# A change to a kernel

A Trainium2 kernel in raw Bass. Each change is traced through the code before it is run; then its result is given, and at the end why.

## The inputs

From the reference program:

~~~python
D_MODEL = 1024
BATCH = 1
SEQ = 512
DEPTH = 2
MIX_WIDTH = D_MODEL
POOL_WIDTH = MIX_WIDTH // 4
POOL_WINDOWS = (2, 4, 8, 16)
POOL_GROUPS = len(POOL_WINDOWS)
POOL_GROUP_DIM = POOL_WIDTH // POOL_GROUPS
HEAD_DIM = 64
ATTN_WIDTH = MIX_WIDTH - POOL_WIDTH
N_HEADS = ATTN_WIDTH // HEAD_DIM
DILATED_PATTERNS = ((128, 1), (512, 4), (2048, 16))
ROPE_THETA = 500000.0
ROPE_DIM = HEAD_DIM // 4
D_FF = 2816
IN_PROJ_WIDTH = POOL_WIDTH + 3 * ATTN_WIDTH
NORM_EPS = 1e-6
MASK_VALUE = -1e30
DEPTH_2 = 1
D_MIX = D_MODEL
D_A = D_MIX // 2
D_B = D_MIX - D_A
H_A = D_A // HEAD_DIM
H_B = D_B // HEAD_DIM
N_KV = 2
GQA = H_B // N_KV
D_KV = N_KV * HEAD_DIM
CHUNK = 128
CMP_BLOCK = 32
CMP_STRIDE = 16
CMP_HIDDEN = 256
SEL_BLOCK = 64
N_SELECT = 16
WINDOW = 512
Q_BLOCK = 128
N_GATES = 3
D_IN = 2 * D_A + D_B + 6 * D_KV + N_GATES * H_B
D_FF_2 = int(math.ceil(8 * D_MODEL / 3 / 256)) * 256
EPS = 1e-6
NEG = -1e30
FORCE = 1e4
_first_inputs = second_inputs
def setup_inputs(seed=0):
    out = dict(first_inputs(seed))
    for name, value in second_inputs(seed + 1).items():
        if name != "x":
            out[name + "_2"] = value
    return out
def setup_inputs(seed=0):
    import zlib
    import numpy as np
    out = dict(_drawn_inputs(seed))
    spreads = {}
    factors = {}
    for name, (base, spread) in spreads.items():
        noise = np.random.default_rng([zlib.crc32(name.encode()), seed]).standard_normal(out[name].shape)
        drawn = base * np.exp(spread * noise) if base else spread * noise
        out[name] = __import__('jax').numpy.asarray(drawn.astype(out[name].dtype))
    for name, factor in factors.items():
        out[name] = (out[name] * factor).astype(out[name].dtype)
    return out
~~~

## The kernel

This version passes the check below. Parts that the changes do not touch are left out, as marked.

~~~python
from contextlib import ExitStack
import numpy as np
import concourse.bass as bass
from concourse import mybir
F32 = mybir.dt.float32
F32R = mybir.dt.float32r
I32 = mybir.dt.int32
ALU = mybir.AluOpType
ACT = mybir.ActivationFunctionType
P = 128
T = 512
D = 1024
KT = D // P
# ... lines 14 to 17 left out
HD = 64
EPS = 1e-6
SCALE = HD ** -0.5
NEG = -1e30
POOL_W = 256
PAIRS = 6
# ... lines 24 to 26 left out
STEPS = PAIRS * 8
# ... lines 28 to 31 left out
NCMP = (T - 32) // 16 + 1
# ... lines 33 to 42 left out
ORDER2 = [12, 13, 4, 5, 6, 7, 0, 1, 2, 3, 14, 16, 15, 17, 8, 9, 10, 11]
HEAD_ORDER = np.r_[0:8, 16:40, 8:16, 40:64]
ROPE_READS = 5
LAG2 = 3
def down_bank(m):
    return 4 + m % 4
TILES2 = (3, 0, 2, 1)
def shape_constants():
    p = np.arange(P)[:, None]
    c = np.arange(T + 384)[None, :]
    d = c - 384 - p
    count = (np.abs(d) <= 64) * 1 + ((d % 4 == 0) & (np.abs(d) <= 256)) + (d % 16 == 0)
    band = np.where(count > 0, np.log(np.maximum(count, 1)) / SCALE, NEG)
    tri = np.where(c[:, :T] - 384 <= p, 0.0, NEG)
    tq = (np.arange(NQ)[None, :, None] * P + np.arange(P)[:, None, None])
    seen = (16 * np.arange(NCMP)[None, None, :] + 31) <= tq
    pos = np.arange(T)
    inv = np.zeros((P, 2, T))
    for g, w in enumerate(WINDOWS):
        lo = np.maximum(pos - w // 2, 0)
        hi = np.minimum(pos + w - 1 - w // 2, T - 1)
        inv[64 * (g % 2):64 * (g % 2) + 64, g // 2, :] = 1.0 / (hi - lo + 1)
    dim = np.tile(HEAD_ORDER, 2)
# ... lines 66 to 72 stand in the diff
    return {k: np.ascontiguousarray(v.astype(np.float32)) for k, v in out.items()}
def build(nc, d):
    ctx = ExitStack()
    with ctx:
        def sem(name):
            return ctx.enter_context(nc.semaphore(name))
        def sb(name, shape, dt=F32, at=ctx):
            return at.enter_context(nc.sbuf_tensor(name, shape, dt))
        parts = ExitStack()
        xh = sb("xh", [P, KT, T], F32R, at=parts)
        xl = sb("xl", [P, KT, T], F32R, at=parts)
        parts.close()
        sc2 = sb("sc2", [P, 4, 2, T])
        pt2 = sb("pt2", [P, 2, 2, T])
        vst = sb("vst", [P, 2, NQ, HD])
        parts_rest = sb("parts_rest", [P, 3, T])
        x = sb("x", [P, KT, T])
        raw = sb("raw", [P, 2, 2, 8 * P])
        wh = sb("wh", [P, 2, 8, P], F32R)
        wl = sb("wl", [P, 2, 8, P], F32R)
        sq = sb("sq", [P, 4, T])
        rstd = sb("rstd", [P, T])
        ident = sb("ident", [P, P])
# ... lines 96 to 101 left out
        room = sb("room", [P, 24])
        block1 = ExitStack()
        cos = sb("cos", [P, T], at=block1)
        sin = sb("sin", [P, T], at=block1)
        band = sb("band", [P, T + 384], at=block1)
        invcount = sb("invcount", [P, 2, T], at=block1)
        poolw = sb("poolw", [P, DEPTH, 2, HD], at=block1)
        mix1 = ExitStack()
        on = sb("on", [P, T], at=mix1)
        cosr = sb("cosr", [P, T], at=mix1)
        sinr = sb("sinr", [P, T], at=mix1)
        mh1 = sb("mh1", [P, KT, T], F32R, at=mix1)
        ml1 = sb("ml1", [P, KT, T], F32R, at=mix1)
        vraw = sb("vraw", [P, T], at=mix1)
        qk = sb("qk", [P, 2, T], at=mix1)
        qs = sb("qs", [P, 2, 2, T], F32R, at=mix1)
        ks = sb("ks", [P, 2, 2, T], F32R, at=mix1)
        kl = sb("kl", [P, 2, 2, T], F32R, at=mix1)
        vtok = sb("vtok", [P, 2, NQ, P], at=mix1)
        sc = sb("sc", [P, 3, T], at=mix1)
        pt = sb("pt", [P, 4, T], at=mix1)
        recb = sb("recb", [P, 8, HD], at=mix1)
        ropet = sb("ropet", [P, 2, T], at=mix1)
# ... lines 125 to 132 stand in the diff
        ffn = ExitStack()
        acth = sb("acth", [P, FT, T], F32R, at=ffn)
        actl = sb("actl", [P, FT, T], F32R, at=ffn)
        gn = sb("gn", [P, 2, T], at=ffn)
        un = sb("un", [P, 2, T], at=ffn)
        ffn.close()
        block1.close()
        mix2 = ExitStack()
        gu = sb("gu", [P, 4, T], at=mix2)
        bsb = sb("bsb", [P, 4, P], at=mix2)
        causal = sb("causal", [P, P], at=mix2)
        tri = sb("tri", [P, T], at=mix2)
        w2k = sb("w2k", [P, 2, P], at=mix2)
        w2v = sb("w2v", [P, 2, HD], at=mix2)
        kdup = sb("kdup", [P, 2, NKV, T], at=mix2)
        vall = sb("vall", [P, 2, NQ, P], at=mix2)
        qall = sb("qall", [P, 4, T], at=mix2)
        oall = sb("oall", [P, 4, T], at=mix2)
        vcall = sb("vcall", [P, NKV, HD], at=mix2)
        rstd2 = sb("rstd2", [P, T], at=mix2)
        wg = sb("wg", [P, KT, NGATE], at=mix2)
        wgh = sb("wgh", [P, KT, NGATE], F32R, at=mix2)
        wgl = sb("wgl", [P, KT, NGATE], F32R, at=mix2)
# ... lines 156 to 225 left out
        both_means = sem("both_means")
        root_done = sem("root_done")
        rstd_done = sem("rstd_done")
        gain12_set = sem("gain12_set")
        gu_evac = sem("gu_evac")
        silu_done = sem("silu_done")
        act_part = sem("act_part")
        act_done = sem("act_done")
        acc_done = sem("acc_done")
        trig = sem("trig")
        trig_act = sem("trig_act")
        tables_done = sem("tables_done")
        pool_step = sem("pool_step")
        pool_evac = sem("pool_evac")
        proj_read = sem("proj_read")
        qk_hi = sem("qk_hi")
        qk_lo = sem("qk_lo")
        v_evac = sem("v_evac")
        rope_a = sem("rope_a")
        rope_done = sem("rope_done")
        vt_done = sem("vt_done")
        vtok_done = sem("vtok_done")
# ... lines 248 to 254 stand in the diff
        num_done = sem("num_done")
        on_done = sem("on_done")
        zeroed = sem("zeroed")
        ot_done = sem("ot_done")
        tr_done = sem("tr_done")
        pte_done = sem("pte_done")
        pv_done = sem("pv_done")
        poolmm_done = sem("poolmm_done")
        out_turn = sem("out_turn")
        pe_turn = sem("pe_turn")
        mh_done = sem("mh_done")
        ml_done = sem("ml_done")
        evac2 = sem("evac2")
        half2 = sem("half2")
        gelu_in = sem("gelu_in")
        gelu_done = sem("gelu_done")
        sq2_done = sem("sq2_done")
        ss2_done = sem("ss2_done")
        mean2 = sem("mean2")
        root2 = sem("root2")
        rstd2_done = sem("rstd2_done")
        wg_part = sem("wg_part")
# ... lines 277 to 333 left out
        def _(sp):
            def load_pair(pair, e, first):
                if not first:
                    sp.wait_ge(split_done, pair * 2 - 2)
                sp.dma_start(raw[:, e, :, :], d["stream"][pair]).then_inc(raw_in[e], 16)
# ... lines 339 to 346 left out
            for dst, name in ((wst, "ws_2"), (causal, "c_causal"), (tri, "c_tri"), (cmpbias, "c_cmpbias"),
                              (cmpseen, "c_cmpseen"), (wg, "wg_2"), (gateb, "gate_b_2"), (vec2, "vec_2"),
                              (poscol, "pos_2"), (w2v, "w2v_2")):
                sp.dma_start(dst[tuple([slice(None)] * len(dst.shape))], d[name]).then_inc(const2_in, 16)
# ... lines 351 to 369 left out
        def _(pool):
            def split_units(i):
                for e in range(2):
                    for h in range(2):
# ... lines 374 to 382 left out
                        nc.gpsimd.tensor_tensor(wl[:, h, :, :], src, wh[:, h, :, :].bitcast(F32),
                                                ALU.subtract).then_inc(split_done, 1)
            with pool.Fori(0, DEPTH) as l:
                with pool.Fori(0, U_FFN // 4 + 1) as i:
                    split_units(l * (U_LAYER // 4) + i)
                nc.gpsimd.memset(kl[:, :, :, :].bitcast(F32), 0.0).then_inc(zeroed, 1)
# ... lines 389 to 395 left out
        def _(pe):
# ... lines 397 to 433 left out
            def unit_blocks(u, slot, bank, ks, hi=xh, lo=xl):
                for k in ks:
# ... lines 436 to 438 left out
                if ks[-1] == KT - 1:
# ... lines 440 to 452 left out
                        unit, k = divmod(m * FT + f, KT)
                        if m == 0:
                            pe.wait_ge(act_done, f + 1 + n * FT)
                        if k == 0:
                            pe.wait_ge(split_done, unit + 1 + (u0 + 2 * FT))
                        mm = split_product(B[down_bank(m)][:, :], unit % 2, k, acth[:, f, :], actl[:, f, :],
                                           f == 0, f == FT - 1)
                        if k == KT - 1:
                            mm.then_inc(unit_used, 1)
                        elif f == FT - 1:
                            mm.then_inc(acc_done, 1)
            def mixer1(l):
                u0 = l * U_LAYER + U_FFN
                first_units(l * 3 + 1, u0, B[0:2], lambda: sum_of_sums(l * 3 + 1, B[7]))
                unit_blocks(u0 + 2, 0, B[6], range(KT))
                for n, bank in ((3, B[3]), (4, B[4])):
                    unit_blocks(u0 + n, n % 2, bank, range(KT))
                def fill(j, work, count):
                    slot = (1 + j) % 2
                    for n, k in [work.pop(0) for _ in range(count)]:
                        if k == 0:
                            pe.wait_ge(proj_read, l * U_PROJ + (2 if j == 0 and n < 2 else j * 3 + (4 + n)))
                        unit_blocks(u0 + (5 + j * 3 + n), (slot + n) % 2, B[(slot + n) % 2], [k])
# ... lines 476 to 483 stand in the diff
                    nc.tensor.matmul(o[:, :], qs[:, e, a, i:i + P], kl[:, e, a, :], start=False, stop=True)\
                        .then_inc(s_done, 1)
                def value_turn(j):
                    pe.wait_ge(v_evac, l * PAIRS + (j + 1))
                    pe.wait_ge(on_done, l * PAIRS + (j + 1))
                    for kt in range(NQ):
                        tr = nc.tensor.transpose(B[6][:, kt * P:(kt + 1) * P], vraw[:, kt * P:(kt + 1) * P], ident[:, :])
                    tr.then_inc(vt_done, 1)
                def turn(g):
                    pe.wait_ge(exp_done, l * STEPS + (g + 1))
                    pe.wait_ge(pte_done, l * STEPS + (g + 1))
                    for kt in range(NQ):
                        tr = nc.tensor.transpose(B[(3, 4)[g % 2]][:, kt * P:(kt + 1) * P],
                                                 sc[:, g % 3, kt * P:(kt + 1) * P], ident[:, :])
                    tr.then_inc(tr_done, 1)
                def values(h):
                    j, half = h // 2, h % 2
                    if half == 0:
                        pe.wait_ge(vtok_done, l * PAIRS + (j + 1))
                        pe.wait_ge(num_done, l * PAIRS + (j + 1))
                    pe.wait_ge(pte_done, l * STEPS + (4 * h + 6))
                    q = 2 * P * half
                    for kt in range(NQ):
                        for a in range(2):
                            r = slice(HD * a, HD * (a + 1))
# ... lines 509 to 528 left out
                    for s in range(8):
                        g = 8 * j + s
                        if s == 0 and work:
                            fill(j, work, FILL[s])
                        scores(g)
                        if s > 0 and work:
                            fill(j, work, FILL[s])
                        if s == 1:
                            value_turn(j)
                        if g == 2:
                            pe.wait_ge(proj_read, l * U_PROJ + 5)
                        if g >= 2:
                            turn(g - 2)
                        if s == 2 and j > 0:
                            values(2 * j - 1)
                        if s == 3 and j > 0:
                            reciprocal_rows(j - 1)
                        if s == 6:
                            values(2 * j)
                        if j == PAIRS - 1 and s in (4, 5):
                            pooled_map(s - 4)
                turn(STEPS - 2)
                turn(STEPS - 1)
# ... lines 552 to 565 stand in the diff
                feed_forward(l * 2, l * 3, l * 3, l * U_LAYER)
                mixer1(l)
                feed_forward(l * 2 + 1, l * 3 + 2, l * 3 + 2, l * U_LAYER + (U_FFN + U_PROJ + U_OUT))
            u0 = U_BLOCK2
            pe.wait_ge(x_done, 6 * 8 + 6)
            def both_sums():
                sum_of_sums(7, B[0])
                sum_of_sums(7, B[1], cos)
            first_units(6, u0, B[4:6], both_sums)
            def gate_products():
                pe.wait_ge(wg_done, 1)
                for k in range(KT):
                    o = B[0][0:NGATE, :]
                    nc.tensor.matmul(o, wgh[:, k, :], xh[:, k, :], start=(k == 0), stop=False)
                    nc.tensor.matmul(o, wgh[:, k, :], xl[:, k, :], start=False, stop=False)
                    mm = nc.tensor.matmul(o, wgl[:, k, :], xh[:, k, :], start=False, stop=(k == KT - 1))
                mm.then_inc(gate_mm, 1)
            def gate_turn():
                pe.wait_ge(gate_b, 1)
                pe.wait_ge(cmp_done, 3)
                for i in range(NQ):
                    tr = nc.tensor.transpose(B[0][:, NGATE * i:NGATE * (i + 1)], qall[0:NGATE, 0, i * P:(i + 1) * P],
                                             ident[0:NGATE, 0:NGATE])
# ... lines 589 to 749 left out
        def _(act):
# ... lines 751 to 754 left out
            act.nop().then_inc(pte2_done, 2)
            act.nop().then_inc(cpt_done, 1)
            def squares(at, src, scale=1.0):
                act.wait_ge(sq_used, at + 1)
                nc.scalar.activation(square_place(at), src, ACT.Square, scale=scale).then_inc(sq_done, 1)
            def root(prep, of=rstd):
                act.wait_ge(mean_done, prep + 1)
                nc.scalar.activation(of[:, :], of[:, :], ACT.Sqrt).then_inc(root_done, 1)
            def prepare(prep, gains_of):
                scaled_parts(prep, gains_of)
                root(prep)
            def scaled_parts(prep, gains_of):
                for m in range(KT):
                    act.wait_ge(x_done, prep * 8 + (m + 1))
                    nc.scalar.activation(xh[:, m, :], x[:, m, :], ACT.Identity, scale=gains_of(m))\
                        .then_inc(xh_done, 1)
                    squares(prep * 8 + m, x[:, m, :])
            def feed_forward(n):
                with act.Fori(0, FT // 2) as i:
                    for e in range(2):
                        act.wait_ge(gu_evac, i * 4 + (n * 2 * FT + (2 * e + 1)))
                        nc.scalar.activation(gn[:, e, :], gn[:, e, :], ACT.Silu).then_inc(silu_done, 1)
            def high_q(pair, e):
# ... lines 778 to 793 stand in the diff
                    act.wait_ge(pv_done, l * HALVES + (h + 1))
                    nc.scalar.activation(turned(h)[:, 4 * a:4 * a + 4, P * i:P * (i + 1)],
                                         B[(3, 4)[g % 2]][:, :].rearrange("p (k n) -> p k n", k=NQ), ACT.Copy)\
                        .then_inc(pte_done, 1)
                def spread_reciprocals(j):
                    act.wait_ge(rec_done, l * PAIRS + (j + 1))
                    nc.scalar.activation(recb[:, :, :], srec[:, :].rearrange("p (c a) -> p c a", a=1)
                                         .to_broadcast([P, 8, HD]), ACT.Copy).then_inc(rb_done, 1)
                def numerators(j):
                    act.wait_ge(pv_done, l * HALVES + (2 * j + 4))
                    nc.scalar.activation(on[:, :], B[7][:, :], ACT.Copy).then_inc(num_done, 1)
                def high_output(j):
                    act.wait_ge(on_done, l * PAIRS + (j + 3))
                    nc.scalar.activation(mh1[:, 2 + j, :], on[:, :], ACT.Copy).then_inc(mh_done, 1)
                for j in range(PAIRS):
                    e, more = j % 2, j < PAIRS - 1
                    for s in range(8):
# ... lines 811 to 819 stand in the diff
                            act.wait_ge(vt_done, l * PAIRS + (j + 1))
                            nc.scalar.activation(vtok[:, e, :, :], B[6][:, :].rearrange("p (k n) -> p k n", k=NQ),
                                                 ACT.Copy).then_inc(vtok_done, 1)
                        if s == 3 and j > 0:
                            numerators(j - 1)
                        if s == 4 and more:
                            high_q(l * PAIRS + (j + 1), 1 - e)
# ... lines 827 to 833 stand in the diff
                            nc.scalar.activation(mh1[:, t, :], B[t][:, :], ACT.Identity,
                                                 scale=poolscale[:, l, t:t + 1]).then_inc(mh_done, 1)
                copy_turn(STEPS - 2)
                copy_turn(STEPS - 1)
                spread_reciprocals(PAIRS - 1)
                numerators(PAIRS - 1)
                high_output(PAIRS - 1)
            def angles():
                act.wait_ge(trig, 4)
                nc.scalar.activation(sin[:, :], sin[:, :], ACT.Sin).then_inc(trig_act, 1)
                act.wait_ge(trig, 7)
                nc.scalar.activation(cos[:, :], cos[:, :], ACT.Sin).then_inc(trig_act, 1)
            act.wait_ge(gains_in, 16)
            for l in range(DEPTH):
                scaled_parts(l * 3, lambda m: gains[:, l, 0, m:m + 1])
                if l == 0:
                    for dst, name in ((ident, "c_ident"), (gains2, "gains2"), (band, "c_band"),
                                      (invcount, "c_invcount"), (poolw, "poolw"), (poolscale, "poolscale")):
                        act.dma_start(dst[tuple([slice(None)] * len(dst.shape))], d[name]).then_inc(const_in, 16)
                    act.dma_start(sin[:, :].bitcast(I32), d["positions"].to_broadcast([P, T])).then_inc(pos_in, 16)
                    act.dma_start(ropecol[:, :], d["c_rope"]).then_inc(pos_in, 16)
                root(l * 3)
                feed_forward(l * 2)
# ... lines 857 to 863 left out
            for m in range(KT):
                act.wait_ge(x_done, 6 * 8 + (m + 1))
                nc.scalar.activation(xh[:, m, :], x[:, m, :], ACT.Identity, scale=gain12[:, m:m + 1])\
# ... lines 867 to 881 left out
            def hidden_copy(which, bank):
                act.wait_ge(hid_tr, which + 1)
                nc.scalar.activation(hid[:, which, :, :],
                                     bank[:, CH:CH + 2 * HD].rearrange("p (m n) -> p m n", m=2)[:, :, 0:NKV * NCMP],
                                     ACT.Copy).then_inc(hid_done, 1)
# ... lines 887 to 902 left out
            nc.scalar.activation(qall[0:NGATE, 0, :], qall[0:NGATE, 0, :], ACT.Sigmoid, bias=gateb[:, 0:1])\
                .then_inc(gate_b, 1)
            for t in range(4):
                act.wait_ge(gt_mm, t + 1)
                nc.scalar.activation(gvtok[:, t, :, :], B[1 + 2 * (t % 2)][:, :].rearrange("p (c n) -> p c n", c=NQ),
                                     ACT.Copy).then_inc(gt_done, 1)
            def normed(n, src, scratch, base):
# ... lines 910 to 913 left out
                if n == 1:
                    for c in range(2):
                        act.wait_ge(v2_mm, c + 1)
                        nc.scalar.activation(vall[:, c, :, :], B[1 + 2 * c][:, :].rearrange("p (k n) -> p k n", k=NQ),
                                             ACT.Copy).then_inc(v2_done, 1)
                root_of(n)
                for t in range(4):
                    act.wait_ge(norm_mul, 4 * (n - 1) + t + 1)
                    nc.scalar.activation(mh2[:, base + t, :], src[:, t, :], ACT.Copy).then_inc(mh2_done, 1)
            normed(1, gu, oall, 0)
            def copy_turn2(g, s):
# ... lines 925 to 928 left out
                for c, bank in ((0, B[6]), (1, B[0])):
                    nc.scalar.activation(pt2[:, s % 2, c, 0:n], bank[:, 0:n], ACT.Copy).then_inc(pte2_done, 1)
            def compressed_exp(g, hh):
                act.wait_ge(ct_done, g * 4 + (hh + 1))
                nc.scalar.activation(scc[:, :, :], scc[:, :, :], ACT.Exp, scale=SCALE).then_inc(ce_done, 1)
            def compressed_copy(g, hh):
# ... lines 935 to 937 left out
                nc.scalar.activation(ptc[0:NCMP, hh % 2, :], B[5][0:NCMP, :], ACT.Copy).then_inc(cpt_done, 1)
            with act.Fori(0, NKV) as g:
# ... lines 940 to 943 left out
                nc.scalar.activation(kch[:, :], kcall[:, bass.ds(g, 1), :].rearrange("p a t -> p (a t)"), ACT.Copy)\
                    .then_inc(hi2_done, 1)
                for n in range(2):
                    nc.scalar.activation(kh2[:, n, :], kdup[:, n, bass.ds(g, 1), :].rearrange("p a t -> p (a t)"),
                                         ACT.Copy).then_inc(hi2_done, 1)
                for hd in range(4):
                    r = slice(HD * (hd % 2), HD * (hd % 2 + 1))
                    if hd % 2 == 0:
                        act.wait_ge(evac2, 15 + hd // 2)
                    nc.scalar.activation(qs2[r, hd, :], qall[r, bass.ds(g * 2 + hd // 2, 1), :]
                                         .rearrange("p a t -> p (a t)"), ACT.Copy).then_inc(hi2_done, 1)
                for s in range(16):
# ... lines 956 to 959 left out
                    for c in range(2):
                        src = sc2[:, s % 4, c, 0:n]
                        nc.scalar.activation(src, src, ACT.Exp, bias=sneg2[:, s % 2, c:c + 1], scale=SCALE,
                                             accum_out=sden2[:, s % 2, c:c + 1]).then_inc(exp2_done, 1)
# ... lines 964 to 982 left out
        def _(dve):
            V = nc.vector
            dve.nop().then_inc(t_done, 2)
# ... lines 986 to 990 left out
            def angles():
# ... lines 992 to 1003 left out
                V.tensor_scalar(k[:, :], a[:, :], 1.0 / TURN, MAGIC, ALU.mult, ALU.add).then_inc(tables_done, 1)
                dve.wait_ge(tables_done, 1)
                V.tensor_scalar(k[:, :], k[:, :], -MAGIC, None, ALU.add).then_inc(tables_done, 1)
                for n, c in enumerate((C1, C2, C3)):
                    dve.wait_ge(tables_done, 2 + n)
                    V.scalar_tensor_tensor(a[:, :], k[:, :], -c, a[:, :], ALU.mult, ALU.add).then_inc(tables_done, 1)
# ... lines 1010 to 1012 left out
                V.tensor_scalar(k[:, :], a[:, :], TURN / 4, None, ALU.add).then_inc(trig, 1)
# ... lines 1014 to 1016 left out
                V.tensor_tensor(k[:, :], k[:, :], rstd[:, :], ALU.add).then_inc(trig, 1)
# ... lines 1018 to 1020 left out
                V.tensor_scalar(cos[:, :], cos[:, :], ropecol[:, 1:2], ropecol[:, 2:3], ALU.mult, ALU.add)\
# ... lines 1022 to 1028 left out
            def inverse_rms(prep, number, bank):
                dve.wait_ge(ss_done, number + 1)
                V.tensor_scalar(rstd[:, :], bank[:, :], 1.0 / D, EPS, ALU.mult, ALU.add).then_inc(mean_done, 1)
                invert(rstd, prep)
            def add_squares(at, to, first):
# ... lines 1034 to 1036 left out
                else:
                    dve.wait_ge(sq_used, at + 4 - (to is cos))
                    V.tensor_tensor(to[:, :], to[:, :], square_place(at), ALU.add).then_inc(sq_used, 1)
            def low_part(ready, m, g):
                dve.wait_ge(xh_done, ready * 8 + (m + 1))
                V.scalar_tensor_tensor(xl[:, m, :], x[:, m, :], g, xh[:, m, :].bitcast(F32), ALU.mult, ALU.subtract)\
                    .then_inc(xl_done, 1)
            def update(m, factor, bank, sem_, value):
                dve.wait_ge(sem_, value)
                V.scalar_tensor_tensor(x[:, m, :], B[bank][:, :], factor, x[:, m, :], ALU.mult, ALU.add)\
# ... lines 1047 to 1058 left out
            def feed_forward(n):
# ... lines 1060 to 1066 left out
                def finish(f, e, at):
# ... lines 1068 to 1075 left out
                    V.tensor_tensor(lo, un[:, e, :], h.bitcast(F32), ALU.subtract).then_inc(act_done, 1)
# ... lines 1077 to 1093 left out
            def mixer1(l):
                u0 = l * U_LAYER + U_FFN
                dve.wait_ge(const_in, 16 * N_CONST)
                V.tensor_tensor(cosr[:, :], cos[:, :], rstd[:, :], ALU.mult).then_inc(pool_step, 1)
                V.tensor_tensor(sinr[:, :], sin[:, :], rstd[:, :], ALU.mult).then_inc(pool_step, 1)
                ps = l * POOL_OPS
                dve.wait_ge(pool_step, ps + 2)
                dve.wait_ge(zeroed, l * 3 + 3)
                def rope(pair, which, u, bank, part=None):
                    n = pair * 2 + which
                    if part != 1:
                        dve.wait_ge(unit_used, u + 3)
                        V.tensor_tensor(ropet[:, 1, :], bank[:, :], cosr[:, :], ALU.mult).then_inc(rope_a, 1)
                    for a in {None: range(4), 0: (0, 1), 1: (2, 3)}[part]:
                        b = a ^ 1
                        V.tensor_tensor(ropet[32 * b:32 * b + 32, 0, :], bank[32 * a:32 * a + 32, :],
                                        sinr[32 * a:32 * a + 32, :], ALU.mult).then_inc(rope_a, 1)
                    if part != 0:
                        dve.wait_ge(rope_a, n * ROPE_READS + ROPE_READS)
                        dve.nop().then_inc(proj_read, 1)
                        V.tensor_tensor(qk[:, which, :], ropet[:, 0, :], ropet[:, 1, :], ALU.add)\
                            .then_inc(rope_done, 1)
                        dve.wait_ge(rope_done, n + 1)
                def low_q(pair, e):
# ... lines 1118 to 1133 stand in the diff
                    dve.wait_ge(v_evac, pair + 1)
                    dve.nop().then_inc(proj_read, 1)
# ... lines 1136 to 1142 stand in the diff
                inner = slice(PAD, PAD + T)
                add, mul, sub = ALU.add, ALU.mult, ALU.subtract
                pool_ops = [
                    (2, win[:, :, 1:E], padded[:, :, 0:E - 1], padded[:, :, 1:E], add),
                    (3, win16[:, PAD - 6:PAD + T + 6], win[:, 1, PAD - 7:PAD + T + 5],
                     win[:, 1, PAD - 5:PAD + T + 7], add),
                    (4, win[high, 1, inner], win[high, 0, PAD - 1:PAD + T - 1],
                     win[high, 0, PAD + 1:PAD + T + 1], add),
                    (5, win[high, 0, inner], win[high, 1, inner], invcount[high, 0, :], mul),
                    (5, win[low, 0, inner], win[low, 0, inner], invcount[low, 0, :], mul),
                    (7, win[:, 1, PAD - 4:PAD + T + 4], win16[:, PAD - 6:PAD + T + 2],
                     win16[:, PAD - 2:PAD + T + 6], add),
                    (8, win16[high, inner], win[high, 1, PAD - 4:PAD + T - 4],
                     win[high, 1, PAD + 4:PAD + T + 4], add),
                    (8, win[low, 1, inner], win[low, 1, inner], invcount[low, 1, :], mul),
                    (10, win[high, 1, inner], win16[high, inner], invcount[high, 1, :], mul),
                    (11, padded[:, :, inner], win[:, :, inner], padded[:, :, inner], sub),
                ]
                def pool_out(t):
                    dve.wait_ge(unit_used, u0 + (t + 6))
                    V.tensor_tensor(padded[:, t, PAD:PAD + T], B[3 + t][:, :], rstd[:, :], ALU.mult)\
                        .then_inc(pool_evac, 1)
                    dve.wait_ge(pool_evac, l * 2 + (t + 1))
# ... lines 1166 to 1170 left out
                def pool_low(t):
                    dve.wait_ge(mh_done, l * 8 + (t + 6))
                    V.scalar_tensor_tensor(ml1[:, t, :], B[t][:, :], poolscale[:, l, t:t + 1],
                                           mh1[:, t, :].bitcast(F32), ALU.mult, ALU.subtract).then_inc(ml_done, 1)
                def reciprocals(j):
                    dve.wait_ge(exp_done, l * STEPS + (8 * j + 8))
                    V.reciprocal(srec[:, :], sden[:, j % 2, :]).then_inc(rec_done, 1)
                def normalise(j):
                    dve.wait_ge(num_done, l * PAIRS + (j + 2))
                    dve.wait_ge(ot_done, l * PAIRS + (j + 1))
                    V.tensor_tensor(on[:, :], on[:, :], B[6][:, :], ALU.mult).then_inc(on_done, 1)
                def low_output(j, done):
                    dve.wait_ge(mh_done, l * 8 + done)
                    V.tensor_tensor(ml1[:, 2 + j, :], on[:, :], mh1[:, 2 + j, :].bitcast(F32), ALU.subtract)\
                        .then_inc(ml_done, 1)
                for j in range(PAIRS):
                    e, more = j % 2, j < PAIRS - 1
                    pair, u = l * PAIRS + (j + 1), u0 + (5 + j * 3)
                    slot = (1 + j) % 2
                    for s in range(8):
                        g = 8 * j + s
                        dve.wait_ge(s_done, l * STEPS + (g + 1))
                        dve.wait_ge(tr_done, l * STEPS + (g + 1))
# ... lines 1194 to 1203 stand in the diff
                            pool_out(s)
                        if s == 1 and j > 0:
                            reciprocals(j - 1)
                        if s == 4 and j > 0:
                            normalise(j - 1)
                        if s in (2, 3) and more:
# ... lines 1210 to 1229 stand in the diff
                dve.wait_ge(x_in[part], 16)
                dve.nop().then_inc(x_done, 2)
            dve.wait_ge(gains_in, 16)
            first = prepared(0, 0, lambda m: gains[:, 0, 0, m:m + 1])
            for m in range(KT):
                first(m)
            for l in range(DEPTH):
                uf, uo = l * U_LAYER, l * U_LAYER + (U_FFN + U_PROJ)
                inverse_rms(l * 3, l * 3, B[7])
                ffn_unit[0] = uf
                feed_forward(l * 2)
                if l == 0:
                    angles()
                updates(0.5, down_done(l * 2, uf), prepared(l * 3 + 1, l * 3 + 1, lambda m: gains[:, l, 1, m:m + 1]),
                        down_bank)
                inverse_rms(l * 3 + 1, l * 3 + 1, B[7])
                mixer1(l)
                updates(1.0, lambda m: (unit_used, uo + (m + 3)),
                        prepared(l * 3 + 2, l * 3 + 2, lambda m: gains[:, l, 2, m:m + 1]))
                inverse_rms(l * 3 + 2, l * 3 + 2, B[7])
                ffn_unit[0] = uo + U_OUT
                feed_forward(l * 2 + 1)
                if l < DEPTH - 1:
# ... lines 1253 to 1262 left out
            V.tensor_scalar(rstd2[:, :], B[0][:, :], 1.0 / D, EPS, ALU.mult, ALU.add).then_inc(both_means, 1)
# ... lines 1264 to 1266 left out
            V.scalar_tensor_tensor(rstd[:, :], rstd2[:, :], EPS, rstd[:, :], ALU.mult, ALU.add).then_inc(mean_done, 1)
# ... lines 1268 to 1280 left out
            V.tensor_tensor(wgl[:, :, :], wg[:, :, :], wgh[:, :, :].bitcast(F32), ALU.subtract).then_inc(wg_done, 1)
# ... lines 1282 to 1289 left out
            def inverse_rms2(n, b, width):
                dve.wait_ge(ss2_done, n + 1)
                V.tensor_scalar(rstd2[:, :], b[:, :], 1.0 / width, EPS, ALU.mult, ALU.add).then_inc(mean2, 1)
# ... lines 1293 to 1317 left out
            def gated(t):
# ... lines 1319 to 1322 left out
                V.tensor_tensor(svt(t), B[2 * (t % 2)][:, :].rearrange("p (c n) -> p c n", c=NQ),
                                bsb[:, t:t + 1, :].to_broadcast([P, NQ, P]), ALU.add).then_inc(sv_add, 1)
                dve.wait_ge(sv_add, t + 1)
                V.tensor_tensor(gu[:, t, :], gu[:, t, :], shifted[:, t % 2, :], ALU.mult).then_inc(a_done, 1)
            def normed(n, src, base):
# ... lines 1328 to 1330 left out
                for t in range(4):
                    dve.wait_ge(norm_mul, 4 * (n - 1) + t + 1)
                    dve.wait_ge(mh2_done, 4 * (n - 1) + t + 1)
                    V.tensor_tensor(ml2[:, base + t, :], src[:, t, :], mh2[:, base + t, :].bitcast(F32), ALU.subtract)\
# ... lines 1335 to 1341 left out
            for n in range(U_PROJ2):
# ... lines 1343 to 1345 left out
                elif n < 2:
# ... lines 1347 to 1350 left out
                    for kv in range(NKV):
                        r = slice(HD * kv, HD * kv + HD)
# ... lines 1353 to 1356 left out
                    for kv in range(NKV):
                        v = shifted[:, kv, :].rearrange("p (n s two) -> p s n two", s=8, two=2)
                        for half in range(2):
                            V.tensor_tensor(blk[:, which, 8 * half:8 * half + 8, NCMP * kv:NCMP * (kv + 1)],
                                            v[:, :, half:half + NCMP, 0],
                                            poscol[:, which, 8 * half:8 * half + 8]
                                            .rearrange("p (s a) -> p s a", a=1).to_broadcast([P, 8, NCMP]), ALU.add)\
# ... lines 1364 to 1392 left out
            def compressed_max(g, hh):
# ... lines 1394 to 1396 left out
                V.tensor_tensor(scc[:, :, :], B[5][:, 0:NQ * (NCMP + 1)].rearrange("p (i n) -> p i n", i=NQ)[:, :, 0:NCMP],
                                cmpbias[:, :, :], ALU.add).then_inc(ct_step, 1)
# ... lines 1399 to 1401 left out
                V.tensor_tensor(scc[:, :, :], scc[:, :, :], wide(cmax[:, :]), ALU.subtract).then_inc(ct_done, 1)
# ... lines 1403 to 1414 left out
            with dve.Fori(0, NKV) as g:
                dve.wait_ge(hi2_done, g * LOW_PARTS + 1)
                V.tensor_tensor(kcl[:, :], kcall[:, bass.ds(g, 1), :].rearrange("p a t -> p (a t)"),
                                kch[:, :].bitcast(F32), ALU.subtract).then_inc(lo2_done, 1)
                for n in range(2):
                    dve.wait_ge(hi2_done, g * LOW_PARTS + (n + 2))
                    V.tensor_tensor(kl2[:, n, :], kdup[:, n, bass.ds(g, 1), :].rearrange("p a t -> p (a t)"),
                                    kh2[:, n, :].bitcast(F32), ALU.subtract).then_inc(lo2_done, 1)
                def low_queries(hd):
                    a = hd % 2
                    r, o = slice(HD * a, HD * (a + 1)), slice(HD * (1 - a), HD * (2 - a))
                    dve.wait_ge(hi2_done, g * LOW_PARTS + (hd + 4))
                    V.tensor_tensor(qs2[o, hd, :], qall[r, bass.ds(g * 2 + hd // 2, 1), :].rearrange("p a t -> p (a t)"),
                                    qs2[r, hd, :].bitcast(F32), ALU.subtract).then_inc(lo2_done, 1)
# ... lines 1429 to 1454 left out
                for s in range(16):
# ... lines 1456 to 1462 left out
                    for c in range(2):
                        V.tensor_tensor_reduce(sc2[:, s % 4, c, 0:n], B[1 + 2 * c + par][:, 0:n], tri[:, off:off + n],
                                               1.0, -3.0e38, ALU.add, ALU.max, smax2[:, par, c:c + 1])\
                            .then_inc(t2_done, 1)
                    dve.wait_ge(t2_done, G * 2 + 6)
                    V.tensor_scalar(sneg2[:, par, :], smax2[:, par, :], -SCALE, None, ALU.mult).then_inc(neg2_done, 1)
# ... lines 1469 to 1494 left out
def lay_out(inputs):
    a = {k: np.asarray(v) for k, v in inputs.items()}
# ... lines 1497 to 1505 left out
    turned = np.r_[HEAD_ORDER, HD + HEAD_ORDER]
# ... lines 1507 to 1520 left out
    stream = np.empty((U_ALL // 2, P, 2, 8 * P), np.float32)
    for u, unit in enumerate(units):
        stream[u // 2, :, u % 2] = unit.reshape(P, 8 * P)
    def tiles(v):
        v = v.reshape(*v.shape[:-1], -1, P)
        return np.moveaxis(v, -1, 0)
    out = {
# ... lines 1528 to 1530 left out
        "gains": tiles(np.stack([a["ffn1_norm"], a["mix_norm"], a["ffn2_norm"]], 1)),
        "gains2": tiles(np.stack([a["final_norm"], a["norm_mix_w_2"][0], a["norm_ffn_w_2"][0], a["final_norm_w_2"]])),
# ... lines 1533 to 1538 left out
        "vec_2": tiles(np.concatenate([a["gmlp_norm_w_2"], a["out_norm_a_w_2"], a["out_norm_b_w_2"]])),
        "pos_2": np.stack([a["cmp_pos_k_2"][0], a["cmp_pos_v_2"][0]]).reshape(2, SLABS, P).transpose(2, 0, 1),
# ... lines 1541 to 1546 left out
    return {k: np.ascontiguousarray(v) for k, v in out.items()}
def kernel(**inputs):
# ... lines 1549 to 1558 left out
    return np.ascontiguousarray(y.transpose(1, 0, 2).reshape(D, T).T).reshape(1, T, D)
~~~

## The check

Each version is built for the chip and then run in the instruction-level simulator with its race detector on. The run must end, and the outputs must be finite and agree with the reference within bounds. A version can fail by a data race, a semaphore race, a deadlock, NaN or inf, wrong values, a read of memory that it has not written, or a refusal by the build. The simulator fills memory that was never written with NaN and refuses most reads of bytes that still belong to an earlier tile.

## Change 1, to the kernel above

~~~diff
--- before.py
+++ after.py
@@ -66,7 +66,7 @@
     freq = np.where(dim < 16, np.float32(500000.0) ** (-(2 * (dim % 8)).astype(np.float32) / np.float32(16)), 0.0)
     cols = np.stack([freq, dim < 16, dim >= 16, (dim < 8) * 1.0 - ((dim >= 8) & (dim < 16))], 1)
     out = {
-        "c_band": band, "c_tri": tri, "c_cmpbias": np.where(seen, 0.0, NEG), "c_cmpseen": seen,
+        "c_band": -SCALE * band, "c_tri": tri, "c_cmpbias": np.where(seen, 0.0, NEG), "c_cmpseen": seen,
         "c_ident": np.eye(P), "c_ones": np.ones((P, P)), "c_invcount": inv,
         "c_causal": p <= np.arange(P)[None, :], "c_rope": cols,
     }
@@ -125,8 +125,7 @@
         padded = sb("padded", [P, 2, PAD + T + PAD], at=mix1)
         win = sb("win", [P, 2, PAD + T + PAD], at=mix1)
         win16 = sb("win16", [P, PAD + T + PAD], at=mix1)
-        smax = sb("smax", [P, 8], at=mix1)
-        sneg = sb("sneg", [P, 8], at=mix1)
+        smin = sb("smin", [P, 8], at=mix1)
         sden = sb("sden", [P, 2, 8], at=mix1)
         srec = sb("srec", [P, 8], at=mix1)
         mix1.close()
@@ -248,7 +247,6 @@
         s_done = sem("s_done")
         dve_turn = sem("dve_turn")
         t_done = sem("t_done")
-        neg_done = sem("neg_done")
         exp_done = sem("exp_done")
         rec_done = sem("rec_done")
         rb_done = sem("rb_done")
@@ -476,8 +474,8 @@
                 def scores(g):
                     j, s = g // 8, g % 8
                     e, a, i = j % 2, s % 2, P * (s // 2)
-                    if s == 0:
-                        pe.wait_ge(qk_lo, l * PAIRS * 4 + (j * 4 + 4))
+                    if s < 2:
+                        pe.wait_ge(qk_lo, l * PAIRS * 4 + (j * 4 + 3 + s))
                     pe.wait_ge(t_done, l * STEPS + (g + 1))
                     o = B[(5, 2)[g % 2]]
                     nc.tensor.matmul(o[:, :], qs[:, e, a, i:i + P], ks[:, e, a, :], start=True, stop=False)
@@ -552,14 +550,14 @@
                 def out_blocks(m, ks_):
                     unit_blocks(u0 + (U_PROJ + m), m % 2, B[m], ks_, mh1, ml1)
                 pe.wait_ge(ml_done, l * 8 + 8)
-                out_blocks(0, range(4))
+                out_blocks(0, range(2))
                 values(HALVES - 1)
-                out_blocks(0, range(4, KT - 1))
                 reciprocal_rows(PAIRS - 1)
-                out_blocks(1, range(KT - 1))
+                out_blocks(0, range(2, KT - 1))
+                out_blocks(1, range(2))
                 pe.wait_ge(ml_done, l * 8 + 9)
                 out_blocks(0, [KT - 1])
-                out_blocks(1, [KT - 1])
+                out_blocks(1, range(2, KT))
                 for m in range(2, KT):
                     out_blocks(m, range(KT))
             for l in range(DEPTH):
@@ -778,16 +776,16 @@
                 act.wait_ge(rope_done, pair * 2 + 1)
                 for a in range(2):
                     r = slice(HD * a, HD * (a + 1))
-                    nc.scalar.activation(qs[r, e, a, :], qk[r, 0, :], ACT.Copy).then_inc(qk_hi, 1)
-            def high_k(pair, e):
+                    nc.scalar.activation(qs[r, e, a, :], qk[r, 0, :], ACT.Copy, scale=-SCALE).then_inc(qk_hi, 1)
+            def high_k(pair, e, a):
                 act.wait_ge(rope_done, pair * 2 + 2)
-                for a in range(2):
-                    for b in (a, 1 - a):
-                        nc.scalar.activation(ks[HD * b:HD * (b + 1), e, a, :], qk[HD * a:HD * (a + 1), 1, :], ACT.Copy)\
-                            .then_inc(qk_hi, 1)
+                for b in (a, 1 - a):
+                    nc.scalar.activation(ks[HD * b:HD * (b + 1), e, a, :], qk[HD * a:HD * (a + 1), 1, :], ACT.Copy)\
+                        .then_inc(qk_hi, 1)
             def mixer1(l):
                 high_q(l * PAIRS, 0)
-                high_k(l * PAIRS, 0)
+                high_k(l * PAIRS, 0, 0)
+                high_k(l * PAIRS, 0, 1)
                 def copy_turn(g):
                     h, a, i = g // 4, g % 2, (g // 2) % 2
                     act.wait_ge(tr_done, l * STEPS + (g + 4))
@@ -811,9 +809,11 @@
                         g = 8 * j + s
                         if g >= 2:
                             copy_turn(g - 2)
-                        act.wait_ge(neg_done, l * STEPS + (g + 1))
-                        nc.scalar.activation(sc[:, g % 3, :], sc[:, g % 3, :], ACT.Exp, bias=sneg[:, s:s + 1],
-                                             scale=SCALE, accum_out=sden[:, e, s:s + 1]).then_inc(exp_done, 1)
+                        if s == 6 and more:
+                            high_k(l * PAIRS + (j + 1), 1 - e, 0)
+                        act.wait_ge(t_done, l * STEPS + (g + 3))
+                        nc.scalar.activation(sc[:, g % 3, :], sc[:, g % 3, :], ACT.Exp, bias=smin[:, s:s + 1],
+                                             scale=-1.0, accum_out=sden[:, e, s:s + 1]).then_inc(exp_done, 1)
                         if s == 1 and j > 0:
                             spread_reciprocals(j - 1)
                         if s == 2:
@@ -827,7 +827,7 @@
                         if s == 5 and j > 0:
                             high_output(j - 1)
                         if s == 6 and more:
-                            high_k(l * PAIRS + (j + 1), 1 - e)
+                            high_k(l * PAIRS + (j + 1), 1 - e, 1)
                         if s >= 6 and not more:
                             t = s - 6
                             act.wait_ge(poolmm_done, l * 2 + (t + 1))
@@ -1118,16 +1118,13 @@
                     dve.wait_ge(qk_hi, pair * 6 + 2)
                     for a in range(2):
                         r, o = slice(HD * a, HD * (a + 1)), slice(HD * (1 - a), HD * (2 - a))
-                        V.tensor_tensor(qs[o, e, a, :], qk[r, 0, :], qs[r, e, a, :].bitcast(F32), ALU.subtract)\
-                            .then_inc(qk_lo, 1)
-                    dve.wait_ge(qk_lo, pair * 4 + 2)
-                def low_k(pair, e):
-                    dve.wait_ge(qk_hi, pair * 6 + 6)
-                    for a in range(2):
-                        r = slice(HD * a, HD * (a + 1))
-                        V.tensor_tensor(kl[r, e, a, :], qk[r, 1, :], ks[r, e, a, :].bitcast(F32), ALU.subtract)\
-                            .then_inc(qk_lo, 1)
-                    dve.wait_ge(qk_lo, pair * 4 + 4)
+                        V.scalar_tensor_tensor(qs[o, e, a, :], qk[r, 0, :], -SCALE, qs[r, e, a, :].bitcast(F32),
+                                               ALU.mult, ALU.subtract).then_inc(qk_lo, 1)
+                def low_k(pair, e, a):
+                    r = slice(HD * a, HD * (a + 1))
+                    dve.wait_ge(qk_hi, pair * 6 + (2 * a + 4))
+                    V.tensor_tensor(kl[r, e, a, :], qk[r, 1, :], ks[r, e, a, :].bitcast(F32), ALU.subtract)\
+                        .then_inc(qk_lo, 1)
                 def v_out(pair, u, bank):
                     dve.wait_ge(unit_used, u + 3)
                     V.tensor_tensor(vraw[:, :], bank[:, :], rstd[:, :], ALU.mult).then_inc(v_evac, 1)
@@ -1136,7 +1133,8 @@
                 rope(l * PAIRS, 0, u0, B[0])
                 rope(l * PAIRS, 1, u0 + 1, B[1])
                 low_q(l * PAIRS, 0)
-                low_k(l * PAIRS, 0)
+                low_k(l * PAIRS, 0, 0)
+                low_k(l * PAIRS, 0, 1)
                 dve.nop().then_inc(dve_turn, 1)
                 E = PAD + T + PAD
                 low, high = slice(0, HD), slice(HD, P)
@@ -1194,10 +1192,7 @@
                         dve.nop().then_inc(dve_turn, 1)
                         off = 384 - P * (s // 2)
                         V.tensor_tensor_reduce(sc[:, g % 3, :], B[(5, 2)[g % 2]][:, :], band[:, off:off + T], 1.0,
-                                               -3.0e38, ALU.add, ALU.max, smax[:, s:s + 1]).then_inc(t_done, 1)
-                        dve.wait_ge(t_done, l * STEPS + (g + 3))
-                        V.tensor_scalar(sneg[:, s:s + 1], smax[:, s:s + 1], -SCALE, None, ALU.mult)\
-                            .then_inc(neg_done, 1)
+                                               3.0e38, ALU.add, ALU.min, smin[:, s:s + 1]).then_inc(t_done, 1)
                         if s == 0:
                             v_out(l * PAIRS + j, u0 + (2 + j * 3 if j == 0 else 4 + j * 3), B[6 if j == 0 else j % 2])
                         if j == 0 and s < 2:
@@ -1210,20 +1205,21 @@
                             rope(pair, 0, u, B[slot], s - 2)
                         if s in (4, 5) and more:
                             rope(pair, 1, u + 1, B[1 - slot], s - 4)
-                        if s == 5 and more:
+                        if s == 6 and more:
                             low_q(pair, 1 - e)
-                        if s == 6 and j > 0:
+                            low_k(pair, 1 - e, 0)
+                        if s == 7 and more:
+                            low_k(pair, 1 - e, 1)
+                        if s == 7 and j > 0:
                             low_output(j - 1, j)
-                        if s == 7 and more:
-                            low_k(pair, 1 - e)
-                        if s in (0, 1, 6) and 1 <= j <= 4:
-                            n = (j - 1) * 3 + (0, 1, 6).index(s)
+                        if s in (0, 1, 7) and 1 <= j <= 4:
+                            n = (j - 1) * 3 + (0, 1, 7).index(s)
                             if n < len(pool_ops):
                                 pool_op(n)
                         if s == 7 and not more:
                             pool_low(0)
+                reciprocals(PAIRS - 1)
                 pool_low(1)
-                reciprocals(PAIRS - 1)
                 normalise(PAIRS - 1)
                 low_output(PAIRS - 1, 8)
             for part in range(4):
~~~

### Trace

1. Hunks in order.
   - `c_band` becomes `-SCALE * band`.
   - `smax` and `sneg` become `smin`, and `neg_done` goes.
   - `scores` waits on `qk_lo` at s = 0 and s = 1, with counts 3 and 4.
   - The PE tail after the last turns is reordered over B[0], B[1], `values` and `reciprocal_rows`.
   - `high_q` gains `scale=-SCALE`, and `high_k` is split by `a`.
   - The exp waits on `t_done`, takes bias `smin` and scale -1.0, and one `high_k` half goes ahead of it at s = 6.
   - `low_q` becomes `scalar_tensor_tensor`, `low_k` is split, and two self-waits on `qk_lo` go.
   - The reduction becomes ADD then MIN from 3.0e38.
   - `low_q`, `low_k`, `low_output` and the third pool slot move to s = 6 or 7, and `reciprocals(PAIRS - 1)` moves before `pool_low(1)`.

2. Arithmetic. qs carries -0.125·q, so the PSUM score is -SCALE·S. The table holds -SCALE·band: `log(count)/SCALE` becomes -log(count), and NEG becomes +1.25e29. The tile is t = -SCALE(S+band), and its minimum is -SCALE·max. Exp of -1.0·t + smin is exp(SCALE(S+band) - SCALE·max), the old value. A masked entry gives exp(-1.25e29) = 0. The start 3.0e38 exceeds every entry, and the diagonal is always unmasked. `c_tri` is formed from `tri`, untouched. Any other reader of `band` would be in lines left out; none is printed.

3. Split precision. The high part is the F32R rounding of -SCALE·q. The low part is `qk*(-SCALE) - qs`, the remainder of the same product; 0.125 is a power of two, so scaling adds no error. Its two tensor inputs are both on rows r, as before, and the output is on o. `low_part` already uses this form with an F32R output. ScalarE computes func(scale·in + bias), as the Trainium skill's ScalarE page states, and an immediate scale is an ordinary operand; for Copy in particular the Trainium skill says only that its operands get special handling. A small doubt stays there.

4. Does exp read `smin` too early? `dve.nop().then_inc(t_done, 2)` starts the count at 2, so t(g) brings it to g+3, exactly what exp waits for: g = 0 waits 3, g = 47 waits 50, and layer 1 adds 48. All increments are DVE's. The old DVE code used the same count before reading the accumulator result.

5. Is `smin[:, s]` overwritten while exp still reads it? t(g+8) waits `tr_done` g+9. `copy_turn(g)` waits g+4 for turn(g), so three are credited at the start, and the wait means turn(g+5), which waited `exp_done` g+6. Exp(g) is long complete. The same chain protects `sc[:, g % 3]`.

6. `qk_hi` per pair: high_q gives 2, high_k a=0 gives 4, a=1 gives 6. `low_q` waits +2, and `low_k` waits 2a+4, that is 4 and 6. `qk_lo`: low_q 1 and 2, low_k(0) 3, low_k(1) 4. `scores` at s = 0 waits j·4+3 and uses a = 0: qs halves, `ks[:, e, 0]` (behind qk_hi 4 through low_k(0)) and `kl[:, e, 0]`. At s = 1 it waits +4, which covers a = 1. Later s run behind both on PE. For pair 0 the three calls run in the same order.

7. Do the dropped self-waits on `qk_lo` guard anything? They might have protected qk against the next rope. The next write of `qk[:, 0]` is at s = 3 of the next j, after DVE waited `s_done` for scores that themselves waited for qk_lo +4. ACT's reads of qk are covered by the qk_hi waits in low_q and low_k. The following `dve_turn` increment may come earlier. No waiter of it is printed, and in the loop it also stands ahead of the step's work, so it does not announce low_k's data there.

8. Does high_k(0) before exp(8j+6) form a cycle? ACT waits `rope_done` pair·2+2, set by DVE at s = 5. DVE at s = 5 needs s_done(8j+5) and turn(8j+2), the latter needing exp(8j+2). The projections come from PE `fill`; `FILL` is not printed. Even if they finished at s = 6, scores(8j+6) needs only t(8j+4), issued before rope's part at s = 4. Nothing reaches exp(8j+6). DVE's low_k(0) at s = 6 then waits for ACT, which first does copy_turn(8j+4): turn(8j+4) needs exp(8j+4), and pv_done 2j+2 is values(2j-1), issued at s = 2. Acyclic. low_k(1) at s = 7 follows exp(8j+6), which needs only t(8j+6).

9. Is `ks[:, 1-e, 0]` still read by scores of pair j-1? ACT has passed t_done for 8j+5, behind s_done 8j+6, so PE is past them.

10. `low_output(j-1)` now at s = 7. It reads `on`; the next ACT write is numerators(j) at s = 3 of j+1, after exp(8j+10), whose t follows low_output on DVE's strict FIFO. For j = 5, ACT's spread_reciprocals(5) waits rec_done of reciprocals(5), which follows low_output(4); numerators(5) comes after. Its mh_done wait of j is met at ACT s = 5.

11. Pool slots: j 1 to 4 with three slots give indices 0 to 11 for 10 operations; n = 2 runs at j=1, s=7, and n = 9 still at j=4, s=0. Order is kept, before the j = 5 pooled maps.

12. Tail. `ml_done` is waited at l·8+9 with 8 increments per layer, so one start credit is implied. l·8+8 is then seven: low_output(0..4), pool_low(0), pool_low(1). reciprocals(5) now precedes pool_low(1) and needs only exp_done 48, which needs nothing PE does later. Rows 0 to 6 of ml1 are ready for `out_blocks(0, range(2, 7))`; row 7 is used only after l·8+9. B[0] sees k = 0,1, then 2..6, then 7; B[1] sees 0,1, then 2..7. Each k occurs once, in different banks, and unit m=0 ends before m=1, so `unit_used` keeps its order.

13. Can reciprocal_rows(5), now before most out_blocks, hang or hit B[6] early? spread_reciprocals(5) needs copy_turn(47) (turn(47) already issued, values(9) done) and rec_done. rec_done follows normalise(4), the last reader of B[6], on DVE. The B[6] concern falls to that one semaphore.

14. Allocation shrinks by 32 bytes, moving only `sden` and `srec`. With everything up to `ropet` at about 92 KiB and `padded`, `win`, `win16` past that, they lie beyond the 96 KiB ffn tiles; `smin` is written by t before any exp.

15. No fault was found. The riskiest access is exp's read of `smin` directly behind the reduction, closed by `act.wait_ge(t_done, l * STEPS + (g + 3))`. The remaining doubt is the Copy with a scale and the unseen lines. The forecast is a pass.

Verdict before the run: it passes the check (chance of passing: 88 in 100).

### Result

The version passed the check. It also gave the right result on a Trainium2 chip.

## Why change 1 passed

A near version failed with a data race:

~~~text
RaceCondition: Single-core race (core 0)
READ(ks) without proper synchronization with prior op WRITE(ks) which is Activation instruction #72, but this READ is only synchronized with Activation instructions through #71.
Prior Instruction I-8829 : ACT Activation out=[dt.float32r@ks_set+131072:[[2048, 64], [1, 512]]] in=[dt.float32@qk_set+512:[[1024, 64], [1, 512]], 0, 1, 0] func=ActivationFunctionType.Copy  update:S[qk_hi]++1
[cut]
~~~

From that version to this one:

~~~diff
--- before.py
+++ after.py
@@ -1123,5 +1123,5 @@
                 def low_k(pair, e, a):
                     r = slice(HD * a, HD * (a + 1))
-                    dve.wait_ge(qk_hi, pair * 6 + (2 * a + 3))
+                    dve.wait_ge(qk_hi, pair * 6 + (2 * a + 4))
                     V.tensor_tensor(kl[r, e, a, :], qk[r, 1, :], ks[r, e, a, :].bitcast(F32), ALU.subtract)\
                         .then_inc(qk_lo, 1)
~~~

The place that the near version broke is the wait in `low_k`. For half a, `high_k` issues two Activation copies of `qk`, the first to rows b = a and the second to rows b = 1 - a, each incrementing `qk_hi`. After the two increments of `high_q`, half 0 ends its copies at counts 3 and 4, half 1 at 5 and 6.

`low_k` itself reads only rows b = a, so `2 * a + 3` would cover its own read. But `scores` reads all of `ks[:, e, a, :]`, and at s = 0 and s = 1 its printed waits are on `qk_lo`, which `low_k` increments, and on `t_done`, whose awaited count is reached before that half's `low_k` is issued. The printed route that orders the matmul behind the second copy is therefore `dve.wait_ge(qk_hi, pair * 6 + (2 * a + 4))`.

The near version's message fits. The prior write, Activation #72 (I-8829), goes to `ks_set+131072` with row step 2048, that is partition 64, e = 0, a = 0, from partition 0 of `qk`: the b = 1 copy. The read is ordered only through #71, the b = 0 copy. The reader is not named; it is likely the `scores` matmul, since `low_k` for a = 0 reads rows 0 to 63. The rule, that a semaphore wait must cover every write by another engine that a later reader depends on, comes from the code and the message.

The trace in hindsight. The forecast was right. Step 6 decided it: "behind qk_hi 4 through low_k(0)" is exactly the order the near version lost, although step 15 ranked the `smin` read as riskier. Steps 3, 7, 8 and 12 leaned on unseen or unstated matter: Copy with a scale, whether anything waits on `dve_turn`, `FILL` and the `ml_done` start credit. The result settles that the Copy with `scale=-SCALE` gives right values, in the simulator and on a chip, and that the moved work neither deadlocks nor raises a detected race.

To carry over. When a wait is split into halves and one engine's increment is passed on to another engine, count the producer's increments up to the last write that the final reader touches, not just the write that the intermediate instruction reads.
